# A change to a kernel

A Trainium2 kernel in Tile. Each change is traced through the code before it is run; then its result is given, and at the end why.

## The inputs

From the reference program:

~~~python
D_MODEL = 2048
BATCH = 1
SEQ = 512
DEPTH = 2
N_MIXERS = 2
GRID_W = 64
N_META = 16
NORM_EPS = 1e-6
ATTN_HEADS = 16
ATTN_KV_HEADS = 8
ATTN_GROUP = ATTN_HEADS // ATTN_KV_HEADS
ATTN_HEAD_DIM = 128
ATTN_WIDTH = ATTN_HEADS * ATTN_HEAD_DIM
ATTN_KV_WIDTH = ATTN_KV_HEADS * ATTN_HEAD_DIM
ATTN_IN = 2 * ATTN_WIDTH + 2 * ATTN_KV_WIDTH
Q_BLOCK = 128
ROPE_THETA = 10000.0
ROPE_AXIS_DIM = ATTN_HEAD_DIM // 2
GLA_HEADS = 4
GLA_KEY_DIM = D_MODEL // 2
GLA_VALUE_DIM = D_MODEL
GLA_HEAD_K = GLA_KEY_DIM // GLA_HEADS
GLA_HEAD_V = GLA_VALUE_DIM // GLA_HEADS
GLA_GATE_RANK = 16
GLA_GATE_NORMALIZER = 16.0
GLA_CHUNK = 64
GLA_IN = 2 * GLA_KEY_DIM + 2 * GLA_VALUE_DIM + 2 * GLA_GATE_RANK
N_ATTN_LAYERS = (DEPTH + 1) // 2
N_GLA_LAYERS = DEPTH // 2
kernel_name = "hybrid_attn_gla_interleaved_encoder"
_drawn_inputs = setup_inputs
def setup_inputs(seed: int = 0) -> dict:
    key = jax.random.key(seed)
    ks = jax.random.split(key, 13)
    f32 = jnp.float32
    nrm = lambda k, shape, scale: jax.random.normal(k, shape, f32) * scale
    return {
        "x": nrm(ks[0], (BATCH, SEQ, D_MODEL), 1.0),
        "meta_tokens": nrm(ks[1], (N_META, D_MODEL), 1.0),
        "pre_norm": 1.0 + nrm(ks[2], (DEPTH, D_MODEL), 0.02),
        "post_norm": 1.0 + nrm(ks[3], (DEPTH, D_MODEL), 0.02),
        "attn_w_in": nrm(ks[4], (N_ATTN_LAYERS, D_MODEL, ATTN_IN), D_MODEL ** -0.5),
        "attn_q_norm": 1.0 + nrm(ks[5], (N_ATTN_LAYERS, ATTN_HEAD_DIM), 0.02),
        "attn_k_norm": 1.0 + nrm(ks[6], (N_ATTN_LAYERS, ATTN_HEAD_DIM), 0.02),
        "attn_w_out": nrm(ks[7], (N_ATTN_LAYERS, ATTN_WIDTH, D_MODEL), ATTN_WIDTH ** -0.5),
        "gla_w_in": nrm(ks[8], (N_GLA_LAYERS, D_MODEL, GLA_IN), D_MODEL ** -0.5),
        "gla_gk_up": nrm(ks[9], (N_GLA_LAYERS, 2, GLA_GATE_RANK, GLA_KEY_DIM), GLA_GATE_RANK ** -0.5),
        "gla_gk_bias": nrm(ks[10], (N_GLA_LAYERS, 2, GLA_KEY_DIM), 0.1),
        "gla_o_norm": 1.0 + nrm(ks[11], (N_GLA_LAYERS, GLA_HEAD_V), 0.02),
        "gla_w_out": nrm(ks[12], (N_GLA_LAYERS, GLA_VALUE_DIM, D_MODEL), GLA_VALUE_DIM ** -0.5),
    }
def setup_inputs(seed=0):
    import zlib
    import numpy as np
    out = dict(_drawn_inputs(seed))
    spreads = {}
    factors = {'attn_k_norm': 2.782, 'gla_o_norm': 4.811}
    for name, (base, spread) in spreads.items():
        noise = np.random.default_rng([zlib.crc32(name.encode()), seed]).standard_normal(out[name].shape)
        drawn = base * np.exp(spread * noise) if base else spread * noise
        out[name] = __import__('jax').numpy.asarray(drawn.astype(out[name].dtype))
    for name, factor in factors.items():
        out[name] = (out[name] * factor).astype(out[name].dtype)
    return out
~~~

## The kernel

This version passes the check below. Parts that the changes do not touch are left out, as marked.

~~~python
import heapq
from itertools import chain
from contextlib import ExitStack
import concourse.bass as bass
import concourse.tile as tile
from concourse import bass_utils, mybir
from concourse.masks import make_identity
from concourse._compat import with_exitstack
F32 = mybir.dt.float32
F32R = mybir.dt.float32r
I32 = mybir.dt.int32
AF = mybir.ActivationFunctionType
ALU = mybir.AluOpType
AX = mybir.AxisListType
PSUM = bass.MemoryType.PSUM
DRAM = bass.MemoryType.DRAM
P = 128
D = 2048
KT = D // P
SEQ = 512
META = 16
T = SEQ + META
HALF = T // 2
EPS = 1e-6
HALVES = ((0, HALF), (HALF, T))
REAL = ((0, SEQ),)
HEADS = 16
KV = 8
# ... lines 29 to 35 stand in the diff
    def after(self, dt, fn):
        self.n += 1
        heapq.heappush(self.heap, (self.t + dt, self.n, fn))
    def pop(self):
        t, _, fn = heapq.heappop(self.heap)
        self.t = max(self.t, t)
        fn()
    def step(self, cost):
        end = self.t + cost
        while self.heap and self.heap[0][0] <= end:
            self.pop()
        self.t = max(self.t, end)
    def drive(self, gen):
        h = {"done": False}
        def go():
            try:
                dt = next(gen)
            except StopIteration:
                h["done"] = True
                return
            self.after(dt, go)
        self.after(0.0, go)
        return h
    def finish(self, *hs):
        while not all(h["done"] for h in hs):
# ... lines 61 to 66 left out
    ctx: ExitStack,
    tc: tile.TileContext,
    x, meta_tokens, pre_norm, post_norm, attn_w_in, attn_q_norm, attn_k_norm, attn_w_out,
    gla_w_in, gla_gk_up, gla_gk_bias, gla_o_norm, gla_w_out, rope_cos, rope_sin, out,
):
    nc = tc.nc
    V, A, G, PE = nc.vector, nc.scalar, nc.gpsimd, nc.tensor
    clk = Clock()
    def pool(stack, name, bufs=1, **kw):
        return stack.enter_context(tc.tile_pool(name=name, bufs=bufs, reuse_waits="tile", **kw))
    const = pool(ctx, "const")
    scratch = pool(ctx, "scratch", space=DRAM)
    upool = pool(ctx, "upool")
    wpool = pool(ctx, "wpool", 3)
    ps_p = pool(ctx, "ps_p", 3, space=PSUM)
# ... lines 82 to 88 stand in the diff
    with tc.high_priority():
        A.preload_act_table_set("natural_log_exp_and_others")
    ident = const.tile([P, P], F32, name="ident")
    make_identity(nc, ident)
    ones = const.tile([P, P], F32, name="ones")
    V.memset(ones, 1.0)
    ones_r = const.tile([P, P], F32R, name="ones_r")
    V.tensor_copy(ones_r, ones)
    cols = const.tile([P, P], F32, name="cols")
    def col(i):
        return cols[:, i:i + 1]
    PRE, POST, BIAS, ONORM, QN, KN = 0, 32, 64, 80, 84, 85
    uh = upool.tile([P, KT, T], F32R, name="uh")
    ul = upool.tile([P, KT, T], F32R, name="ul")
    def split(hi, lo, src):
        A.copy(hi, src)
        V.tensor_tensor(lo, src, hi.bitcast(F32), op=ALU.subtract)
    def rsqrt_inplace(t):
        A.activation(t, t, AF.Ln)
        A.activation(t, t, AF.Exp, scale=-0.5)
    def sigmoid(o, g):
        A.activation(o, g, AF.Exp, scale=-1.0)
        A.activation(o, o, AF.Ln, bias=1.0)
        A.activation(o, o, AF.Exp, scale=-1.0)
    def weights(src, ahead=AHEAD, queue=nc.sync, own=None):
        n = src.shape[-1]
        with tc.high_priority(ahead):
            raw = wpool.tile([P, 1024], F32, tag="wraw", name="wraw", bufs=2)
# ... lines 117 to 121 left out
    def three(ps, wh, wl, k, a, b, first, last):
        PE.matmul(ps, wh, uh[:, k, a:b], start=first, stop=False)
        PE.matmul(ps, wh, ul[:, k, a:b], start=False, stop=False)
        PE.matmul(ps, wl, uh[:, k, a:b], start=False, stop=last)
    def project(src, c0, parts, evac, last_k=None, ws=None):
        ws = ws or [weights(src[:, k0:k0 + 8, c0:c0 + P]) for k0 in (0, 8)]
        for a, b in parts:
            ps = ps_p.tile([P, 512], F32, tag="pp", name="pp")[:, :b - a]
            for k in range(KT):
                wh, wl = ws[k // 8]
                three(ps, wh[:, k % 8], wl[:, k % 8], k, a, b, k == 0, k == KT - 1)
                clk.step(3 * (b - a + 7) / 2400)
                if last_k and (a, b) == parts[-1]:
                    last_k(k)
            evac(ps, a, b)
    def group(srcs, accs, extra, ahead=AHEAD, halves=0, units=None):
        units = units or {}
        order = [(k, p) for p in (0, 1) for k in range(halves)] + [(k, None) for k in range(halves, KT)]
        for k, part in order:
# ... lines 141 to 145 left out
            for ps, i, off, a, b in accs:
                if part is not None and (a, b) != HALVES[part]:
# ... lines 148 to 152 left out
    T1, T3, T4, T2 = range(0, 4 * HALF, HALF)
    KH = KT // 2
    def combine(th, tl, xs, raw=None, n_raw=0, pace=2.4):
# ... lines 156 to 161 left out
        for k in range(KH):
            x = xs[k % len(xs)]
            u = [t[:, k:k + KH + 1:KH].bitcast(F32) for t in (uh, ul)]
            if k >= n_raw:
                V.tensor_tensor(x.rearrange("p (j t) -> p j t", j=2), *u, op=ALU.add)
            q = x.rearrange("p (j t) -> p j t", j=4)
            V.tensor_tensor(q[:, 0:2], q[:, 1::2], q[:, 0:2], op=ALU.subtract)
            V.tensor_tensor(q[:, 3], q[:, 3], q[:, 0], op=ALU.subtract)
            V.tensor_tensor(q[:, 2], q[:, 2], q[:, 3], op=ALU.subtract)
            split(th[:, k], tl[:, k], x)
            load(k + len(xs))
            yield pace
    def seven(src, c, ys, th, tl, free, ps_x):
        def quarter(t, i, j):
            with tc.high_priority(AHEAD + 200):
                nc.sync.dma_start(out=t.rearrange("p (k n) -> p k n", n=P),
                                  in_=src[:, j * KH:(j + 1) * KH, c + i * P:c + (i + 1) * P])
            return t
        def parts(raw):
            with tc.high_priority(AHEAD):
                hi = wpool.tile([P, 1024], F32R, tag="whi", name="whi")
                lo = wpool.tile([P, 1024], F32R, tag="wlo", name="wlo")
# ... lines 184 to 190 stand in the diff
                ps = ps_x.tile([P, 512], F32, tag="x", name="px")[:, :HALF]
            bh, bl = b
            for k in range(KH):
                PE.matmul(ps, w[0][:, k], bh[:, k], start=k == 0 and not more, stop=False, skip_group_check=more)
                PE.matmul(ps, w[0][:, k], bl[:, k], start=False, stop=False, skip_group_check=more)
                PE.matmul(ps, w[1][:, k], bh[:, k], start=False, stop=k == KH - 1,
                          skip_group_check=more)
                clk.step(3 * (HALF + 7) / 2400)
            return ps
        def add(o, ps, y):
            with tc.high_priority(AHEAD + 100):
                V.tensor_tensor(o, ps, y, op=ALU.add)
        def of_u(j, n):
            a, b = HALVES[n]
            return [t[:, j * KH:(j + 1) * KH, a:b] for t in (uh, ul)]
        def of_t(o):
            return [t[:, :, o:o + HALF] for t in (th, tl)]
        a11, a21, a22, s, a12, spare = free
        for t, i, j in ((a11, 0, 0), (a12, 0, 1), (a21, 1, 0), (a22, 1, 1)):
            quarter(t, i, j)
        y1, y2 = ys
        l, r = slice(0, HALF), slice(HALF, T)
        w1 = parts(a11)
        w6 = parts(a12)
        sums(s, a21, a22, ALU.add)
        sums(a21, a11, a21)
        sums(a11, s, a11)
        w2 = parts(a11)
        p1 = ps_p.tile([P, 512], F32, tag="pp", name="pp")[:, :HALF]
        product(w1, of_u(0, 0), p1)
        A.copy(y1[:, l], p1)
        add(y1[:, l], product(w6, of_u(1, 0)), y1[:, l])
        product(w2, of_t(T2), p1, True)
        A.copy(y1[:, r], p1)
        p5 = product(parts(s), of_t(T1))
        A.copy(y2[:, r], p5)
        sums(a11, a12, a11)
        product(parts(a21), of_t(T3), p1, True)
        add(y2[:, r], p1, y2[:, r])
        product(parts(a11), of_u(1, 1), p5, True)
        add(y1[:, r], p5, y1[:, r])
        product(parts(a22), of_t(T4), p1, True)
        A.copy(y2[:, l], p1)
        return [spare, a21, a12, a11, s, a22]
    w_in0 = attn_w_in[0].rearrange("(k p) n -> p k n", p=P)
# ... lines 236 to 238 left out
    TOK = [(t, t * P, P if t < 4 else META) for t in range(5)]
# ... lines 240 to 243 left out
    erow = c0.tile([P, T], F32, name="erow")
    rcol = c0.tile([P, 5], F32, name="rcol")
    def take(wcol):
        qws.append(qws.pop(0))
# ... lines 248 to 253 left out
    def rotate(qw, qs):
# ... lines 255 to 257 left out
        G.tensor_tensor(qw, qw, cos, op=ALU.mult)
        G.tensor_tensor(qs, qs, sin, op=ALU.mult)
        G.tensor_tensor(qw, qw, qs, op=ALU.add)
    def rope(qw, sq, outs, steps):
        rotate(qw, wk.tile([P, T], F32, tag="qs", name="qs"))
        sh = wk.tile([P, T], F32R, tag="sh", name="sh", bufs=1)
        sl = wk.tile([P, T], F32R, tag="sl", name="sl", bufs=1)
        split(sh, sl, sq)
        f = sq
        def sums(a, b):
# ... lines 268 to 270 left out
            with tc.high_priority(AHEAD):
                V.scalar_tensor_tensor(f[:, a:b], ps, 1.0 / P, erow[:, a:b], op0=ALU.mult, op1=ALU.add)
        def late():
# ... lines 274 to 277 left out
        for step, part in zip(steps, HALVES):
            clk.after(step, lambda part=part: sums(*part))
        clk.after(steps[2], late)
    def qk_tiles(p, n):
        kh, kl = [p.tile([P, T], F32R, name=f"k{w}{n}") for w in "hl"]
        qh, ql = [p.tile([P, 2 * T], F32R, name=f"q{w}{n}") for w in "hl"]
        outs = ([(kh, kl, 0, T)], [(qh[:, :T], ql[:, :T], 0, T)],
                [(qh[:, Q1:], ql[:, Q1:], 0, SEQ), (qh[:, T:Q1], ql[:, T:Q1], SEQ, T)])
        return (qh, ql, kh, kl), outs
    Q1 = T + META
    qws = [c0.tile([P, T], F32, name=f"qw{i}") for i in range(3)]
    vt = c0.tile([P, T], F32, name="vt")
# ... lines 290 to 293 left out
    ps_t = pool(st, "ps_t", 2, space=PSUM)
    rows = sp.tile([P, P], F32, name="rows")
    rows0 = sp.tile([KT, P], F32, name="rows0")
    G.memset(rows, 0.0)
    nc.sync.dma_start(out=rows0, in_=pre_norm[0].rearrange("(r p) -> r p", p=P))
    xt = sp.tile([P, 4, D], F32, name="xt")
    xm = sp.tile([META, D], F32, name="xm")
# ... lines 301 to 304 left out
    raw0, raw1 = [wpool.tile([P, 1024], F32, tag="wraw", name="wraw", bufs=2) for _ in range(2)]
    unit0 = {(i, 0): [wpool.tile([P, 1024], F32R, tag=t, name=t) for t in ("whi", "wlo")] for i in range(2)}
    def load_w(i, k, m, queue=nc.sync):
        raw, c, n = ((raw0, 2048, P), (raw1, 0, 256))[i]
        queue.dma_start(out=raw[:, k * n:(k + m) * n].rearrange("p (k n) -> p k n", n=n),
                        in_=w_in0[:, k:k + m, c:c + n])
    def split_w(i, k, m):
# ... lines 312 to 314 left out
        if i and k == 0:
            G.tensor_copy(hi, raw[:, c])
            G.tensor_tensor(lo, raw[:, c], hi.bitcast(F32), op=ALU.subtract)
# ... lines 318 to 329 left out
    warm = ps_t.tile([P, 512], F32, tag="t", name="warm")
    for _ in range(13):
        PE.matmul(warm[:, :P], ones_r, ones_r, start=True, stop=True)
    accs, banks = [], []
    for i, (si, off) in enumerate(((0, 0), (1, 0), (1, P))):
        for j, (a, b) in enumerate(HALVES):
# ... lines 336 to 341 left out
            accs.append((ps, si, off, a, b))
            banks.append((i, ps, a, b))
    with tc.high_priority():
        ct = accs[-1][0]
        PE.transpose(ct[:, :KT], rows0, ident[:KT, :KT])
        pre0 = sp.tile([P, KT], F32, name="pre0")
        A.copy(pre0, ct[:, :KT])
# ... lines 349 to 354 left out
    def meta():
        mt = ps_t.tile([P, 512], F32, tag="t", name="mt")[:, :KT * META].rearrange("p (k m) -> p k m", m=META)
        for k in range(KT):
            PE.transpose(mt[:, k], xm[:, k * P:(k + 1) * P], ident[:META, :META])
        h0m = sp.tile([P, KT, META], F32, name="h0m")
        V.tensor_copy(h0m, mt)
        nc.gpsimd.dma_start(out=h0_d[:, :, SEQ:].rearrange("k p m -> p k m"), in_=h0m)
        um = sp.tile([P, KT, META], F32, name="um")
        V.tensor_tensor(um, h0m, pre0.unsqueeze(2).broadcast_to([P, KT, META]), op=ALU.mult)
# ... lines 364 to 367 left out
    def start_k(k):
        pt = ps_t.tile([P, 512], F32, tag="t", name="pt")
        for t in range(4):
            PE.transpose(pt[:, t * P:(t + 1) * P], xs[t][:, k * P:(k + 1) * P], ident)
# ... lines 372 to 374 left out
        h0 = s2.tile([P, SEQ], F32, tag="h0", name="h0", bufs=6)
        A.copy(h0, pt)
        nc.gpsimd.dma_start(out=h0_d[k][:, :SEQ], in_=h0)
        if k >= 4 and todo:
            square(*todo.pop(0), pt)
        if k >= 8 and todo:
            square(*todo.pop(0), None)
    todo = [(q, t) for q in range(4) for t in range(5)]
    def square(q, t, pt):
        n, c = TOK[t][2], q * 512
        xq, total = xs[t][:, c:c + 512], ssq[:n, t, q:q + 1]
        if pt is not None:
            A.activation(pt[:n], xq, AF.Square, accum_out=total)
        else:
            junk = s2.tile([P, 512], F32, tag="junk", name="junk", bufs=1)[:n]
# ... lines 390 to 409 left out
    group([(w_in0, 2048, P), (w_in0, 0, 256)], accs, start, 0, halves=3,
          units={(i, 0): [t.rearrange("p (k n) -> p k n", n=n) for t in unit0[i, 0]] for i, n in ((0, P), (1, 256))})
    ct = ps_t.tile([P, 512], F32, tag="t", name="ct")
    PE.transpose(ct[:, :P], rows, ident)
    V.tensor_copy(cols, ct[:, :P])
    V.tensor_scalar(col(QN), col(QN), SCALE, None, op0=ALU.mult)
    for i, ps, a, b in banks:
        A.copy(qws[i][:, a:b], ps)
    V.reduce_sum(ss, ssq, axis=AX.X)
    V.tensor_scalar(ss, ss, 1.0 / D, EPS, op0=ALU.mult, op1=ALU.add)
    V.tensor_copy(rcol, ss)
    rsqrt_inplace(rcol)
    mrow = [ps_t.tile([P, 512], F32, tag="t", name="mrow") for _ in range(2)]
    for t, c, n in TOK:
        dg = s2.tile([P, P], F32, tag="dg", name="dg", bufs=5)
        V.tensor_scalar(dg, ident, ss[:, t:t + 1], None, op0=ALU.mult)
        PE.matmul(mrow[0][:, c:c + n] if t < 4 else mrow[1][:, :n], ones, dg[:, :n], start=True, stop=True)
    V.tensor_copy(rrow[:, :SEQ], mrow[0])
    V.tensor_copy(rrow[:, SEQ:], mrow[1][:, :META])
    V.tensor_scalar(erow, rrow, EPS, None, op0=ALU.mult)
# ... lines 430 to 436 left out
    th, tl = [ta.tile([P, KH, 4 * HALF], F32R, name=f"t0{w}") for w in "hl"]
    quarters = [ta.tile([P, 4 * HALF], F32, name=f"x0{i}") for i in range(4)]
    yp = pool(la, "yp0")
    fr = pool(la, "fr0")
    ps_t = pool(ps0, "ps_t0", 2, space=PSUM)
    ps_x = pool(la, "ps_x0", 3, space=PSUM)
    def first_group():
        for qw, w in zip(qws, (KN, QN, QN)):
# ... lines 445 to 447 left out
            for a, b in HALVES:
                parts = fr.tile([P, 2, HALF], F32R, tag="qs", name="shl")
                sh, sl = parts[:, 0], parts[:, 1]
                split(sh, sl, sq[:, a:b])
                yield 4.4
                ps = ps_t.tile([P, 512], F32, tag="t", name="ssq")[:, :HALF]
                PE.matmul(ps, ones_r, sh, start=True, stop=False)
                PE.matmul(ps, ones_r, sl, start=False, stop=True)
                V.scalar_tensor_tensor(sq[:, a:b], ps, 1.0 / P, erow[:, a:b], op0=ALU.mult, op1=ALU.add)
                yield 0.2
            rotate(qw, fr.tile([P, T], F32, tag="qs", name="qs"))
            rsqrt_inplace(sq)
            yield 9.4
            V.tensor_tensor(qw, qw, sq, op=ALU.mult)
            yield 0.4
    def y_tiles():
        return [yp.tile([P, T], F32, tag=f"y{i}", name=f"y{i}") for i in range(2)]
    built = clk.drive(combine(th, tl, quarters))
    for h in range(3):
        y = yp.tile([P, T], F32, tag=f"y{h % 2}", name="y")
        project(w_in0, 4096 + h * P, HALVES, lambda ps, a, b: A.copy(y[:, a:b], ps))
        nc.gpsimd.dma_start(out=g_d[h], in_=y)
        if h == 1:
# ... lines 471 to 485 stand in the diff
    ps_s = pool(ps0, "ps_s", space=PSUM)
    ps_o = pool(ps0, "ps_o", space=PSUM)
    wk = pool(l0, "wk0", 2)
    pk = pool(l0, "pk0")
    qks = [qk_tiles(pk, i) for i in range(2)]
    for qw, outs in zip(qws, qks[0][1]):
        for hi, lo, a, b in outs:
            split(hi, lo, qw[:, a:b])
# ... lines 494 to 513 stand in the diff
                PE.transpose(ps[:, t * P:(t + 1) * P], vt[:, t * P:(t + 1) * P], ident)
            for t in range(4):
                pst = ps[:, t * P:(t + 1) * P]
                A.activation(vh[:, t, :], pst, AF.Copy, scale=rcol[:, t:t + 1])
                V.scalar_tensor_tensor(vl[:, t, :], pst, rcol[:, t:t + 1], vh[:, t, :].bitcast(F32),
                                       op0=ALU.mult, op1=ALU.subtract)
            pm = ps_t.tile([P, 512], F32, tag="t", name="vpm")[:META, :P]
            PE.transpose(pm, vt[:, SEQ:T], ident)
            rm = rcol[:META, 4:5]
            A.activation(vm[0:META], pm, AF.Copy, scale=rm)
# ... lines 524 to 548 stand in the diff
            nc.gpsimd.dma_start(out=og_d[h], in_=og)
    def silu(gr):
        gs = wa.tile([P, T], F32, tag="gs", name="gs", bufs=2)
        sigmoid(gs, gr)
        G.tensor_tensor(gs, gs, gr, op=ALU.mult)
        return gs
    def gate(h, last_k=None):
        gr = wa.tile([P, T], F32, tag="gr", name="gr", bufs=2)
# ... lines 557 to 563 stand in the diff
            PE.matmul(s[:, i], ql, kh[:, a:b], start=False, stop=False)
            PE.matmul(s[:, i], qh, kl[:, a:b], start=False, stop=True)
        mx = wa.tile([P, 1], F32, tag="mx", name="mx")[:n]
        sm = wa.tile([P, 1], F32, tag="sm", name="sm")[:n]
        V.reduce_max(mx, s, axis=AX.XY, negate=True)
# ... lines 569 to 585 stand in the diff
            A.copy(pmt[:, c:c + m], pm[:, qc:qc + m])
            V.tensor_tensor(pmt[64:, c:c + m], pm[64:, qc:qc + m], pmt[64:, c:c + m].bitcast(F32), op=ALU.subtract)
    def p_tiles():
        ph = wa.tile([P, 4, 272], F32R, tag="ph", name="ph")
# ... lines 590 to 596 stand in the diff
        for t in range(4):
            PE.matmul(o, vh[:, t, :], ph[:, t, :n], start=(t == 0), stop=False)
# ... lines 599 to 644 stand in the diff
            nxt = qkv(g + 1)
# ... lines 646 to 652 stand in the diff
        if g + 1 < KV:
            clk.finish(att, stored)
            qk, vv = nxt
            held = o_sb
    clk.finish(stored)
    last_gs = [gate(14)]
    slots = qws + [vt] + [wk.tile([P, T], F32, tag=tag, name="ogr") for tag in ("qs", "sq")]
    NS = len(slots)
    def load_og(k):
        if k < 14:
            nc.sync.dma_start(out=slots[k % NS], in_=og_d[k])
    def reload(k):
        if k < 14:
            og = slots[k % NS]
        else:
            if k == 14:
                clk.finish(att)
            og = o_sb[k - 14]
# ... lines 671 to 676 left out
    last_gs.append(gate(15, lambda k: reload(k - 10) if 10 <= k < 10 + EARLY else None))
    accs0, banks0 = [], []
    for m in range(2):
        for j, (a, b) in enumerate(HALVES):
            ps = (ps_t.tile([P, 512], F32, tag="t", name="po") if m and j else
                  ps_p.tile([P, 512], F32, tag="pp", name="pp"))[:, :b - a]
            accs0.append((ps, 0, m * P, a, b))
            banks0.append((m, ps, a, b))
    group([(w_out0, 0, 256)], accs0, lambda k, _: reload(k) if k >= EARLY else None)
# ... lines 686 to 691 left out
    G.memset(ups.bitcast(F32), 0.0)
    la = ExitStack()
    yp = pool(la, "yp", 2)
    quarters = [yp.tile([P, 4 * HALF], F32, name=f"x{i}", bufs=1) for i in range(2)]
    acc = yp.tile([P, T], F32, name="acc", bufs=1)
    sx = ExitStack()
    xp = pool(sx, "xp")
    th, tl = [xp.tile([P, KH, 4 * HALF], F32R, name=f"s{w}") for w in "hl"]
    xs = quarters + [xp.tile([P, 4 * HALF], F32, name=f"xs{i}") for i in range(2)]
    def y_tile(i):
        return yp.tile([P, T], F32, tag=f"y{i}", name=f"y{i}")
    def outgoing(m, y, a, b):
        if m == 0:
            A.activation(acc[:, a:b], y[:, a:b], AF.Square)
        else:
            sq = xp.tile([P, T], F32, tag="sq", name="sq", bufs=2)[:, :b - a]
            A.activation(sq, y[:, a:b], AF.Square)
            G.tensor_tensor(acc[:, a:b], acc[:, a:b], sq, op=ALU.add)
        if b == T:
            nc.gpsimd.dma_start(out=y_d[m], in_=y)
    ys = [y_tile(i) for i in range(2)]
    for m, ps, a, b in banks0:
        A.copy(ys[m][:, a:b], ps)
        outgoing(m, ys[m], a, b)
    ps0.close()
    ps_x = pool(sx, "ps_x2", 4, space=PSUM)
    built = clk.drive(combine(th, tl, xs, og_d, 6, 3.0))
    for m in range(2, 5):
        y = y_tile(m % 2)
        def plain(ps, a, b):
            A.copy(y[:, a:b], ps)
            outgoing(m, y, a, b)
        project(w_out0, m * P, HALVES, plain)
    clk.finish(built)
    free = [wpool.tile([P, 1024], F32, tag="wraw", name="wraw", bufs=2) for _ in range(2)]
    free += [q[:, :1024] for q in xs]
    for m in range(5, KT - 3, 2):
        ys = [y_tile(i) for i in range(2)]
        free = seven(w_out0, m * P, ys, th, tl, free, ps_x)
        for i in range(2):
            outgoing(m + i, ys[i], 0, T)
# ... lines 733 to 735 left out
    t2 = pool(tr, "t2", 2)
    hs = [tp.tile([P, T], F32, name=f"h{k}") for k in range(KT)]
    for m in range(KT - 3):
        clk.after(6.0 + 1.25 * m, lambda m=m: nc.gpsimd.dma_start(out=hs[m], in_=y_d[m]))
# ... lines 740 to 743 left out
    G.memset(wl.bitcast(F32), 0.0)
    for d in range(2):
        split(wl[:, :, d * 32:d * 32 + 16], wl[:, :, 64 + d * 32:80 + d * 32], wr[:, :, d * 16:d * 16 + 16])
    for t in lrs:
        G.memset(t.bitcast(F32), 0.0)
    fold = tp.tile([P, 64], F32, name="fold")
    for r in (0, 64):
        V.tensor_copy(fold[r:r + 64], ident[r:r + 64, r:r + 64])
    def squares(m, ps, a, b):
        A.copy(hs[m][:, a:b], ps)
        sq = t2.tile([P, HALF], F32, tag="sq", name="sq")
        A.activation(sq, ps, AF.Square)
        if m < KT - 1:
            G.tensor_tensor(acc[:, a:b], acc[:, a:b], sq, op=ALU.add)
        return sq
    ps_g = pool(tr, "ps_g1", space=PSUM)
    ps_t = pool(tr, "ps_t1", space=PSUM)
    def mean_rsqrt(row, parts, a, b):
        ps = ps_t.tile([P, 512], F32, tag="t", name="ssq")[:, :b - a]
        for i, p in enumerate(parts):
            PE.matmul(ps, ones, p, start=(i == 0), stop=(i == len(parts) - 1))
        V.tensor_scalar(row[:, a:b], ps, 1.0 / D, EPS, op0=ALU.mult, op1=ALU.add)
        rsqrt_inplace(row[:, a:b])
    rings = [q[:, i * HALF:(i + 1) * HALF] for q in quarters for i in range(4)]
    def ring():
        rings.append(rings.pop(0))
        return rings[-1]
    def residual(k, a, b):
# ... lines 772 to 775 left out
        V.tensor_tensor(h, h, h0, op=ALU.add)
        A.activation(hi, h, AF.Copy, scale=col(PRE + KT + k))
        V.scalar_tensor_tensor(ul[:, k, a:b], h, col(PRE + KT + k), hi.bitcast(F32), op0=ALU.mult, op1=ALU.subtract)
    accs1, banks1 = [], []
    for i in range(2):
        for a, b in HALVES:
            ps = ps_g.tile([P, 512], F32, name=f"g{i}{a}")[:, :b - a]
            accs1.append((ps, 0, i * P, a, b))
            banks1.append((i, ps, a, b))
    plr = [(ps_p.tile([P, 512], F32, tag="pp", name="plr")[:, :b - a], a, b) for a, b in HALVES]
    def low_products():
        for k, part in behind:
            for ps, a, b in plr[slice(None) if part is None else slice(part, part + 1)]:
# ... lines 789 to 792 left out
    def low_rank(k, part):
        ahead(1)
        low_products()
        behind.append((k, part))
        if part != 0 and k % 4 == 3:
            for i, t in enumerate((2, 3, 4)):
                clk.after(1.2 + 0.8 * i, lambda t=t: token_major(k - 3, t))
    s1 = tp.tile([P, 5, 4], F32, name="s1")
    V.memset(s1, 1.0)
    def token_major(k, t):
        _, c, n = TOK[t]
        turn[0] += 1
        ps = (ps_p.tile([P, 512], F32, tag="pp", name="ht") if turn[0] % 2 and spare[0] else
              ps_t.tile([P, 512], F32, tag="t", name="ht"))[:n]
        for j in range(4):
            PE.transpose(ps[:, j * P:(j + 1) * P], hs[k + j][:, c:c + n], ident)
        hb = t2.tile([P, 512], F32, tag="hb", name="hb", bufs=4)[:n]
        A.activation(hb, ps, AF.Square, accum_out=s1[:n, t, k // 4:k // 4 + 1])
        if t < 4:
            A.copy(hb, ps)
            nc.gpsimd.dma_start(out=h1_d[t][:, k * P:(k + 4) * P], in_=hb)
    turn, spare = [0], [True]
    def evac(ps, a, b):
        sq = squares(m, ps, a, b)
        if m == KT - 1:
            if a == 0:
                clk.after(3.5, lambda: mean_rsqrt(r0, [acc[:, a:b], sq], a, b))
                clk.after(5.0, lambda: side.append(clk.drive(residuals())))
            else:
                clk.after(3.2, lambda: mean_rsqrt(r0, [acc[:, a:b], sq], a, b))
    TAIL, NB = 3, 10
    side = []
    tasks = [(k, a, b) for a, b in HALVES for k in range(KT)]
    def ahead(n):
        for _ in range(n):
            if tasks:
                residual(*tasks.pop(0))
    def residuals():
        for k in range(KT):
            ahead(1)
            yield 0.6
            if k % 4 == 3:
                for t in range(2):
                    clk.after(3.2 + t, lambda k=k, t=t: token_major(k - 3, t))
            yield 0.6
    own = [None] * 3 + [[tp.tile([P, 1024], F32R, name=f"own{i}{w}") for w in "hl"] for i in range(3)]
    kept = {}
    for part in HALVES:
        for m in range(KT - TAIL, KT):
# ... lines 842 to 844 left out
            project(w_out0, m * P, (part,), evac, ws=kept[m])
# ... lines 846 to 849 left out
    def y_tiles():
        return [yp.tile([P, T], F32, tag=f"y{i}", name=f"y{i}") for i in range(2)]
    ys = y_tiles()
    for i, ps, a, b in banks1:
        A.copy(ys[i][:, a:b], ps)
    lt = r0
    def second_norm():
        V.reduce_sum(r1col, s1, axis=AX.X)
        V.tensor_scalar(r1col, r1col, 1.0 / D, EPS, op0=ALU.mult, op1=ALU.add)
        rsqrt_inplace(r1col)
        rows4 = ps_t.tile([P, 512], F32, tag="t", name="mrow")
        for t, c, n in TOK:
            dg = ring()[:, :P]
            V.tensor_scalar(dg, ident, r1col[:, t:t + 1], None, op0=ALU.mult)
            ps = rows4[:, c:c + n] if t < 4 else ps_p.tile([P, 512], F32, tag="pp", name="mrow")[:, :n]
            PE.matmul(ps, ones, dg[:, :n], start=True, stop=True)
        A.copy(r1row[:, :SEQ], rows4)
        A.copy(r1row[:, SEQ:], ps)
        for ps, a, b in plr:
            V.tensor_tensor(lt[:, a:b], ps, r1row[:, a:b], op=ALU.mult)
    def to_dram(n, c, scale, parts):
        y = yp.tile([P, T], F32, tag=f"y{n % 2}", name="y")
# ... lines 872 to 875 left out
        project(w_in1, c, parts, evac)
    clk.after(5.0, second_norm)
    to_dram(0, 1024, 1.0, HALVES)
    for a, b in HALVES:
        ps = ps_t.tile([P, 512], F32, tag="t", name="lrf")[:64, :b - a]
        PE.matmul(ps, fold, lt[:, a:b], start=True, stop=True)
        for d in range(2):
            pd, t = ps[d * 32:d * 32 + 16], lrs[d]
            A.copy(t[0:16, a:b], pd)
            A.copy(t[32:48, a:b], pd)
# ... lines 886 to 890 left out
    ps_x = pool(la, "ps_x1", 3, space=PSUM)
    th, tl = [ta.tile([P, KH, 4 * HALF], F32R, name=f"t{w}") for w in "hl"]
    quarters += [ta.tile([P, 4 * HALF], F32, name=f"x{i}") for i in range(2, 4)]
    def up_rows(h, ur):
        ur = ur.rearrange("p (d n) -> p d n", d=2)
        nc.sync.dma_start(out=ur, in_=gla_gk_up[0, :, :, h * 256:(h + 1) * 256].rearrange("d r n -> r d n"))
        yield 4.0
        A.copy(ups[0:16], ur)
        A.copy(ups[64:80], ur)
        V.tensor_tensor(ups[32:48], ur, ups[0:16].bitcast(F32), op=ALU.subtract)
    def token_rows(ys, vc):
        c = slice(vc * P, (vc + 2) * P)
        for ts in ((0, 1), (2, 3), (4,)):
            yield 3.2
            ps = ps_v.tile([P, 512], F32, tag="v", name="vps")
            for n, t in enumerate(ts):
                _, a, m = TOK[t]
                for i in range(2):
                    PE.transpose(ps[:m, (2 * n + i) * P:(2 * n + i + 1) * P], ys[i][:, a:a + m], ident)
            for n, t in enumerate(ts):
                m = TOK[t][2]
                st = sa.tile([P, 256], F32, tag="st", name="st", bufs=4)[:m]
                A.activation(st, ps[:m, n * 256:(n + 1) * 256], AF.Copy, scale=r1col[:m, t:t + 1])
                nc.gpsimd.dma_start(out=v_d[t][:m, c], in_=st)
    built = clk.drive(combine(th, tl, quarters))
    clk.drive(up_rows(0, sa.tile([16, SEQ], F32, name="ur", bufs=1)))
    clk.drive(token_rows(ys, 0))
    to_dram(1, 1024 + P, 1.0, HALVES)
# ... lines 919 to 921 left out
    free = [wpool.tile([P, 1024], F32, tag="wraw", name="wraw", bufs=2) for _ in range(2)]
    free += [q[:, :1024] for q in quarters]
    for vc in range(2, 14, 2):
        ys = y_tiles()
        free = seven(w_in1, 2048 + vc * P, ys, th, tl, free, ps_x)
        clk.drive(token_rows(ys, vc))
# ... lines 928 to 939 left out
    G.affine_select(out=mask_f, in_=ones, pattern=[[1, P]], compare_op=ALU.is_ge, fill=0.0, base=0, channel_multiplier=-1)
    G.affine_select(out=mask_b, in_=ones, pattern=[[-1, P]], compare_op=ALU.is_gt, fill=0.0, base=0, channel_multiplier=1)
# ... lines 942 to 948 left out
    for t in am + [vm]:
        G.memset(t.bitcast(F32), 0.0)
# ... lines 951 to 956 left out
    gs = cg.tile([P, 4, SEQ], F32, name="gs")
# ... lines 958 to 961 left out
    def gates(h):
        if h:
            yield from up_rows(h, g2.tile([P, SEQ], F32, tag="gr", name="ur", bufs=1)[:16])
        yield 2.0
        one = ones[:, 0:1].broadcast_to([P, SEQ])
        for d in range(2):
            parts = HALVES if d == 0 else REAL
            n = T if d == 0 else SEQ
            for i in range(2):
                z = g2.tile([P, T], F32, tag="vt" if h == d == 0 else "z", name="z", bufs=1)[:, :n]
                e = g2.tile([P, T], F32, tag="e", name="e", bufs=1)[:, :n]
                for a, b in parts:
                    ps = ps_m.tile([P, 512], F32, tag="m", name="pz")[:, :b - a]
                    PE.matmul(ps, ups[:, d, i * P:(i + 1) * P], lrs[d][:, a:b], start=True, stop=True)
                    A.activation(z[:, a:b], ps, AF.Identity, bias=col(BIAS + d * 8 + h * 2 + i))
                    yield 1.8 if h else 2.5
                A.activation(e, z, AF.Abs)
                A.activation(e, e, AF.Exp, scale=-1.0)
                A.activation(e, e, AF.Ln, bias=1.0)
                V.scalar_tensor_tensor(z, z, 0.0, e, op0=ALU.min, op1=ALU.subtract)
                if d == 0:
                    V.tensor_tensor_scan(bf[:, i, :SEQ], one, z[:, :SEQ], 0.0, op0=ALU.mult, op1=ALU.add)
                    V.tensor_tensor_scan(bf[:, i, SEQ:], one[:, :META], z[:, SEQ:], 0.0, op0=ALU.mult, op1=ALU.add)
                else:
                    V.tensor_tensor_scan(bb[:, i, 1:], one[:, 1:], z[:, :SEQ - 1], 0.0, op0=ALU.mult, op1=ALU.add)
                yield 2.0
# ... lines 988 to 993 left out
    def decayed(src, b, cc, j, sgn, c, n, what):
        full = {"q": 256, "k": P, "km": META}[what]
        e = g2.tile([P, 2, full], F32, tag=f"e{what}", name=f"e{what}", bufs=3 if what == "q" else 2)[:, :, :n]
        if cc is None:
            A.activation(e, b[:, :, c:c + n], AF.Exp, scale=sgn / 16.0)
        else:
            for i in range(2):
                A.activation(e[:, i], b[:, i, c:c + n], AF.Exp, scale=sgn / 16.0,
                             bias=cc[:, i, j, 1:2] if sgn > 0 else cc[:, i, j, 0:1])
# ... lines 1003 to 1012 left out
    def scores(h, slot):
        kf = kfs[h % 2]
        todo = []
        for half in range(2):
            i0 = half * 256
            todo.append((half, "m", 4, i0, 256, True))
            for j in range(4):
                f, b = i0 + 256 > j * P, (j + 1) * P > i0
                lo_i = max(i0, j * P)
                if f:
                    todo.append((half, "f", j, lo_i, i0 + 256 - lo_i, not b))
                if b:
                    todo.append((half, "b", j, i0, min(i0 + 256, (j + 1) * P) - i0, True))
        prev, pend = None, {}
        for item in todo + [None]:
            if item is not None:
                half, d, j, c, n, last = item
                if d == "m":
                    made = (decayed(kf, bf, cf, 4, -1.0, SEQ, META, "km"), decayed(qf, bf, None, 4, 1.0, c, n, "q"))
                    yield 1.5
# ... lines 1033 to 1036 left out
            yield slot / 2
            if prev is not None:
                (half_, d_, j_, c_, n_, last_), (kk, qq) = prev
                if d_ == "m":
                    ps = ps_s.tile([P, 512], F32, tag="s", name="sm")[:META, :256]
                    matmuls(ps, kk, qq)
                    A.copy(am[half_][0:META], ps)
                    A.copy(am[half_][32:32 + META], ps)
                    V.tensor_tensor(am[half_][64:64 + META], ps, am[half_][0:META].bitcast(F32), op=ALU.subtract)
                else:
                    ps = ps_s.tile([P, 512], F32, tag="s", name="ss")[:, c_ - 256 * half_:c_ - 256 * half_ + n_]
                    matmuls(ps, kk, qq)
                    pend[d_] = ps
                    if last_:
                        f, b = pend.pop("f", None), pend.pop("b", None)
                        src = f if b is None else b
                        if f is not None and b is not None:
                            at = g2.tile([P, 256], F32, tag="at", name="at", bufs=1)
                            if j_ * P == 256 * half_:
                                A.copy(at, f)
                                V.copy_predicated(at[:, :P], mask_b.bitcast(I32), b)
                            else:
                                A.copy(at, b)
# ... lines 1060 to 1062 left out
            yield slot / 2
            prev = (item, made) if item is not None else None
    def outputs(h, slot):
        for half in range(2):
            i0 = half * 256
            ogs = [g2.tile([P, 2, 256], F32, tag="eq", name="og", bufs=3) for _ in range(2)]
            acc = g2.tile([P, 512], F32, tag="acc", name="acc", bufs=1)
            for d2 in range(2):
                o = ps_o.tile([P, 2, 256], F32, tag="o", name="o")
                for dd in range(2):
# ... lines 1073 to 1078 left out
                    if dd == 0:
                        yield slot / 2
# ... lines 1081 to 1083 left out
                else:
                    sq = g2.tile([P, T], F32, tag="e", name="sq", bufs=1)[:, :512]
                    A.activation(sq, of, AF.Square)
                    V.tensor_tensor(acc, acc, sq, op=ALU.add)
                V.tensor_tensor(ogs[d2], o, gs[:, 2 * d2:2 * d2 + 2, i0:i0 + 256], op=ALU.mult)
# ... lines 1089 to 1104 left out
    def value_tile(h, i):
        vt = g2.tile([P, T], F32, tag="vt", name="vt", bufs=1)
        project(w_in1, 2048 + h * 512 + i * P, HALVES, lambda ps, a, b: A.copy(vt[:, a:b], ps))
        dv = slice(i * P, (i + 1) * P)
        def late():
# ... lines 1110 to 1117 left out
        def later():
            pm = ps_m.tile([P, 512], F32, tag="m", name="vpm")[:META, :P]
# ... lines 1120 to 1127 left out
    def load_v(h):
# ... lines 1129 to 1133 left out
        for t in range(0, 5, ts):
            m = TOK[t][2]
            vt = g2.tile([P, T], F32, tag="vt", name="vt", bufs=1)
            if t < 4:
                vt = vt[:, :512].rearrange("p (t n) -> p t n", t=ts)
                nc.gpsimd.dma_start(out=vt, in_=v_d[t:t + ts, :, c].rearrange("t p n -> p t n"))
            else:
                vt = vt[:m, :n]
# ... lines 1142 to 1189 left out
    have, done = [False] * G_HEADS, [False] * G_HEADS
    sc = clk.drive(heads())
    for h in range(G_HEADS):
# ... lines 1193 to 1206 left out
        for i in range(1 if h == 1 else 0, 4):
            if h == G_HEADS - 1 and i == 3:
                clk.finish(sc)
                slots1 = [kf[:, i, :SEQ] for kf in kfs for i in range(2)] + [qf[:, 0], qf[:, 1]]
                slots1.append(g2.tile([P, T], F32, tag="z", name="ogr", bufs=1)[:, :SEQ])
                slots1.append(g2.tile([P, T], F32, tag="vt", name="ogr", bufs=1)[:, :SEQ])
# ... lines 1213 to 1242 left out
    banks.append(ps_s.tile([P, 512], F32, tag="s", name="pf"))
# ... lines 1244 to 1258 left out
        A.activation(junk, ps, AF.Square, accum_out=ss[:, t, n:n + 1])
# ... lines 1260 to 1265 left out
        A.activation(r, r, AF.Ln, scale=1.0 / D, bias=eps)
        A.activation(r, r, AF.Exp, scale=-0.5)
# ... lines 1268 to 1271 left out
    for t, ps in enumerate(banks):
# ... lines 1273 to 1284 left out
def _rope_tables():
    import numpy as np
    pos = np.arange(SEQ)
    inv = np.float32(10000.0) ** (-np.arange(0, 64, 2, dtype=np.float32) / np.float32(64))
# ... lines 1289 to 1294 left out
def kernel(**inputs):
# ... lines 1296 to 1304 left out
    for name, a in given:
        arrays[f"in_{name}_dram"] = a
        args.append(nc.dram_tensor(f"in_{name}_dram", a.shape, _mybir.dt.from_np(a.dtype), kind="ExternalInput").ap())
    for i, (shape, dtype) in enumerate(_OUTS):
        dt = _mybir.dt.from_np(_np.dtype(dtype))
        args.append(nc.dram_tensor(f"out_{i}_dram", shape, dt, kind="ExternalOutput").ap())
# ... lines 1311 to 1314 left out
~~~

## The check

Each version is built for the chip and then run in the instruction-level simulator with its race detector on. The run must end, and the outputs must be finite and agree with the reference within bounds. A version can fail by a data race, a semaphore race, a deadlock, NaN or inf, wrong values, a read of memory that it has not written, or a refusal by the build. The simulator fills memory that was never written with NaN and refuses most reads of bytes that still belong to an earlier tile. Tile gives a tile its slot at its first write; tiles of one tag take their slots in the order in which the code first writes them, while other ready work may be reordered; a deadlock over slots is found when the kernel is built. The race detector takes semaphore waits and drains, with what follows from them, as order. Queue order serves between TensorE's matmuls and transposes, except in the row-tile case below; on another engine it does not order a compute instruction's write after an earlier compute instruction's read, whatever the distance. It also counts as data races, when nothing orders them, two engines on one PSUM bank and 32-partition quadrant, reads included; two matmuls from different row tiles of one tiling mode into one bank and quadrant; and two Pool instructions in which different Q7 cores both read or both write the same 16 partitions, the cores being counted from each operand's start partition. A wait on an engine's compute instruction covers its earlier compute instructions. Most reads of SBUF or PSUM bytes last written under another tensor's name are refused, padding included.

## Change 1, to the kernel above

~~~diff
--- before.py
+++ after.py
@@ -29,7 +29,7 @@
 G_HEADS = 4
 SCALE = 128 ** -0.5
 AHEAD = 400
-SLOTS = (3.6, 3.4, 3.8, 3.8, 3.8, 3.8, 3.8, 3.5)
+SLOTS = (2.9,) * 7 + (3.2,)
 class Clock:
     def __init__(self):
         self.t, self.n, self.heap = 0.0, 0, []
@@ -82,7 +82,8 @@
     h0_d = scratch.tile([KT, P, T], F32, name="h0_d")
     og_d = scratch.tile([KT, P, T], F32, name="og_d")
     h1_d = scratch.tile([4, P, D], F32, name="h1_d")
-    g_d = scratch.tile([13, P, T], F32, name="g_d")
+    g_d = scratch.tile([21, P, T], F32, name="g_d")
+    r_d = scratch.tile([KV, 2, T], F32, name="r_d")
     kq_d = scratch.tile([4, P, T], F32, name="kq_d")
     v_d = scratch.tile([5, P, D], F32, name="v_d")
     y_d = scratch.tile([13, P, T], F32, name="y_d")
@@ -184,7 +185,7 @@
                 split(hi, lo, raw)
             return [t.rearrange("p (k n) -> p k n", n=P) for t in (hi, lo)]
         def sums(o, a, b, op=ALU.subtract):
-            with tc.high_priority(AHEAD):
+            with tc.high_priority(90):
                 V.tensor_tensor(o, a, b, op=op)
         def product(w, b, ps=None, more=False):
             if ps is None:
@@ -471,15 +472,18 @@
             nc.gpsimd.dma_start(out=cos, in_=rope_cos)
             nc.gpsimd.dma_start(out=sin, in_=rope_sin)
     project(w_in0, 3072, HALVES, lambda ps, a, b: A.copy(vt[:, a:b], ps))
+    y = yp.tile([P, T], F32, tag="y1", name="y")
+    project(w_in0, 3072 + P, HALVES, lambda ps, a, b: A.copy(y[:, a:b], ps))
+    nc.gpsimd.dma_start(out=g_d[14], in_=y)
     clk.finish(built)
     free = [wpool.tile([P, 1024], F32, tag="wraw", name="wraw", bufs=2) for _ in range(2)]
     free += [q[:, :1024] for q in quarters]
     first = clk.drive(first_group())
-    for h in range(3, 13, 2):
+    for c, n in [(4096 + h * P, h) for h in range(3, 13, 2)] + [(3072 + g * P, 13 + g) for g in (2, 4, 6)]:
         ys = y_tiles()
-        free = seven(w_in0, 4096 + h * P, ys, th, tl, free, ps_x)
+        free = seven(w_in0, c, ys, th, tl, free, ps_x)
         for i in range(2):
-            nc.gpsimd.dma_start(out=g_d[h + i], in_=ys[i])
+            nc.gpsimd.dma_start(out=g_d[n + i], in_=ys[i])
     clk.finish(first)
     clk.flush()
     la.close()
@@ -494,20 +498,25 @@
     pb = pool(l0, "pb0")
     wa = pool(l0, "wa0", 2)
     NP = 3
-    REP = 80
-    pn_bufs = [pb.tile([P, T + 96], F32, name=f"pn{i}") for i in range(NP)]
+    REP = 96
+    pn_bufs = [pb.tile([P, SEQ + 96], F32, name=f"pn{i}") for i in range(NP)]
     for t in pn_bufs:
         G.memset(t, 0.0)
     vm_bufs = [pb.tile([REP, P], F32R, name=f"vm{i}") for i in range(2)]
     for t in vm_bufs:
         G.memset(t.bitcast(F32), 0.0)
+    sel = qks[0][0][2][:REP, :P]
+    def make_sel():
+        pick = erow[:REP, :1]
+        V.tensor_tensor(pick, ident[:REP, META:META + 1], ident[:REP, 64 + META:65 + META], op=ALU.add)
+        V.tensor_scalar(sel, ones[:REP], pick, None, op0=ALU.mult)
     n_pn = [0]
     def values(g):
         vh = wa.tile([P, 4, P], F32R, tag="vh", name="vh")
         vl = wa.tile([P, 4, P], F32R, tag="vl", name="vl")
         vm = vm_bufs[g % 2]
         if g:
-            project(w_in0, 3072 + g * P, HALVES, lambda ps, a, b: A.copy(vt[:, a:b], ps))
+            clk.after(4.0, lambda: nc.sync.dma_start(out=vt, in_=g_d[13 + g]))
         def late():
             ps = ps_t.tile([P, 512], F32, tag="t", name="vps")
             for t in range(4):
@@ -524,25 +533,40 @@
             A.activation(vm[64:64 + META], pm, AF.Copy, scale=rm)
             V.scalar_tensor_tensor(vm[32:32 + META], pm, rm, vm[0:META].bitcast(F32),
                                    op0=ALU.mult, op1=ALU.subtract)
-        clk.after(1.2 if g else 2.0, late)
+        clk.after(13.0 if g else 2.0, late)
         return vh, vl, vm
     def qkv(g):
         qk, outs = qks[g % 2]
-        vv = values(g) if g == 1 else None
+        vv = values(g)
         for i, c in enumerate((2048 + g * P, 2 * g * P, (2 * g + 1) * P)):
             qw, sq, evac = take(col(KN if i == 0 else QN))
             project(w_in0, c, HALVES, evac)
             rope(qw, sq, outs[i], (4.0, 8.8, 9.8))
-        return qk, vv or values(g)
+        return qk, vv
+    def inverse(h):
+        rb = wa.tile([P, T], F32, tag="rb", name="rb", bufs=1)
+        nc.sync.dma_start(out=rb, in_=r_d[h // 2, h % 2:h % 2 + 1, :].broadcast_to([P, T]))
+        return rb
+    def divided(gs, rb):
+        by = gs[:, :SEQ].rearrange("p (t q) -> p t q", t=4)
+        G.tensor_tensor(by, by, rb[:, :SEQ].rearrange("p (q t) -> p t q", t=4), op=ALU.mult)
+        G.tensor_tensor(gs[:, SEQ:], gs[:, SEQ:], rb[:, SEQ:], op=ALU.mult)
+    def inverses(g, rs):
+        nc.sync.dma_start(out=r_d[g, :, :SEQ].rearrange("a (p t) -> p a t", t=4),
+                          in_=rs[:, :8].rearrange("p (a t) -> p a t", a=2))
+        for a in range(2):
+            nc.sync.dma_start(out=r_d[g, a, SEQ:].unsqueeze(1), in_=rs[a * META:(a + 1) * META, 8:9])
     def stored_gates(hs, held):
         grs = [wa.tile([P, T], F32, tag="gr", name="gr") for _ in hs]
         for gr, h in zip(grs, hs):
             nc.sync.dma_start(out=gr, in_=g_d[h])
         yield 6.0
         for gr, h in zip(grs, hs):
+            rb = inverse(h)
             yield 5.0
             V.tensor_tensor(gr, gr, rrow, op=ALU.mult)
             gs = silu(gr)
+            divided(gs, rb)
             yield 4.0
             og = held[h % 2]
             V.tensor_tensor(og, og, gs, op=ALU.mult)
@@ -557,7 +581,7 @@
         project(w_in0, 4096 + h * P, HALVES,
                 lambda ps, a, b: V.tensor_tensor(gr[:, a:b], ps, rrow[:, a:b], op=ALU.mult), last_k)
         return silu(gr)
-    def softmax(n, qh, ql, kh, kl):
+    def softmax(n, qh, ql, kh, kl, inv):
         s = ps_s.tile([P, 2, 512], F32, tag="s", name="s")[:n, :, :HALF]
         for i, (a, b) in enumerate(HALVES):
             PE.matmul(s[:, i], qh, kh[:, a:b], start=True, stop=False)
@@ -569,17 +593,19 @@
         pn = pn_bufs[n_pn[0] % NP][:n]
         n_pn[0] += 1
         A.activation(pn[:, :T].rearrange("p (a b) -> p a b", a=2), s, AF.Exp, bias=mx, accum_out=sm)
-        V.reciprocal(sm, sm)
-        V.tensor_scalar(pn[:, :SEQ], pn[:, :SEQ], sm, None, op0=ALU.mult)
-        V.tensor_scalar(pn[:, T:].rearrange("p (r m) -> p r m", r=3)[:, :, :META],
-                        pn[:, SEQ:T].unsqueeze(1).broadcast_to([n, 3, META]), sm, None, op0=ALU.mult)
+        tail = pn[:, SEQ:].rearrange("p (r m) -> p r m", r=3)
+        A.activation(tail[:, 1:, :META], s[:, 1, HALF - META:].unsqueeze(1).broadcast_to([n, 2, META]), AF.Exp, bias=mx)
+        if inv is None:
+            V.reciprocal(tail[:, ::2, META], sm.broadcast_to([n, 2]))
+        else:
+            V.reciprocal(inv[:n], sm)
         return pn
     def transposed(pn, n, puts):
         pt = ps_t.tile([P, 512], F32, tag="t", name="pT").rearrange("p (t q) -> p t q", t=4)
         for t in range(4):
             PE.transpose(pt[:, t, :n], pn[:, t * P:(t + 1) * P], ident[:n, :n])
         pm = ps_t.tile([P, 512], F32, tag="t", name="pTm")[:REP]
-        PE.transpose(pm[:, :n], pn[:, T:T + REP], ident[:n, :n])
+        PE.transpose(pm[:, :n], pn[:, SEQ:], ident[:n, :n])
         for (ph, pl, pmt), qc, c, m in puts:
             A.copy(ph[:, :, c:c + m], pt[:, :, qc:qc + m])
             V.tensor_tensor(pl[:, :, c:c + m], pt[:, :, qc:qc + m], ph[:, :, c:c + m].bitcast(F32), op=ALU.subtract)
@@ -590,7 +616,7 @@
         pl = wa.tile([P, 4, 272], F32R, tag="pl", name="pl")
         pmt = wa.tile([REP, 272], F32R, tag="pmt", name="pmt")
         return ph, pl, pmt
-    def weighted(pts, c, n, vv, o_sb):
+    def weighted(pts, c, n, vv, o_sb, divide):
         ph, pl, pmt = pts
         vh, vl, vm = vv
         o = ps_o.tile([P, 512], F32, tag="o", name="o")[:, :n]
@@ -599,46 +625,58 @@
             PE.matmul(o, vh[:, t, :], pl[:, t, :n], start=False, stop=False)
             PE.matmul(o, vl[:, t, :], ph[:, t, :n], start=False, stop=False)
         PE.matmul(o, vm, pmt[:, :n], start=False, stop=True)
-        A.copy(o_sb[:, c:c + n], o)
-    def attention(qk, vv, o_sb, slot):
+        if not divide:
+            A.copy(o_sb[:, c:c + n], o)
+            return
+        sums = ps_t.tile([P, 512], F32, tag="t", name="sums")[:, :n]
+        PE.matmul(sums, sel, pmt[:, :n], start=True, stop=True)
+        A.copy(o_sb[:, c:c + n], sums)
+        V.tensor_tensor(o_sb[:, c:c + n], o, o_sb[:, c:c + n], op=ALU.mult)
+    def attention(g, qk, vv, o_sb, slot):
         qh, ql, kh, kl = qk
         q0 = (0, Q1)
-        todo = []
-        for a in range(2):
-            pts = [None]
-            todo += [(P, q0[a] + t * P, [(pts, 0, t * P, P)], [(pts, 0, 256, a)] if t else [], t == 0)
-                     for t in range(2)]
-        late = [[None], [None]]
-        todo.append((2 * META, SEQ, [(late[a], a * META, 256, META) for a in range(2)], [], True))
-        for a in range(2):
-            todo += [(P, q0[a] + 256 + t * P, [(late[a], 0, t * P, P)], [(late[a], 256, 272, a)] if t else [], False)
-                     for t in range(2)]
+        last = g == KV - 1
+        rs = None if last else wa.tile([P, 9], F32, tag="rs", name="rs")
+        early, late = [[[None], [None]] for _ in range(2)]
+        def tile_of(a, t):
+            cell, end = (late, 272) if t > 1 else (early, 256)
+            t2 = t % 2
+            done = t2 and not (t > 1 and a == 0)
+            return (P, q0[a] + t * P, [(cell[a], 0, t2 * P, P)], [(cell[a], 256 * (t > 1), end, a)] if done else [],
+                    [] if t2 else [cell[a]], a * 4 + t)
+        todo = [tile_of(0, t) for t in range(4)]
+        todo.append((2 * META, SEQ, [(late[a], a * META, 256, META) for a in range(2)], [(late[0], 256, 272, 0)],
+                     [late[1]], 8))
+        first = tile_of(1, 2)
+        todo += [first[:4] + ([],) + first[5:], tile_of(1, 3), tile_of(1, 0), tile_of(1, 1)]
         prev = None
         for item in todo + [None]:
             if item is not None:
-                n, c, puts, ends, fresh = item
-                pn = softmax(n, qh[:, c:c + n], ql[:, c:c + n], kh, kl)
+                n, c, puts, ends, fresh, i = item
+                pn = softmax(n, qh[:, c:c + n], ql[:, c:c + n], kh, kl, None if last else rs[:, i:i + 1])
             yield slot / 2
             if prev is not None:
-                n_, _, puts_, ends_, fresh_ = prev[0]
-                if fresh_:
-                    for cell, *_ in puts_:
-                        cell[0] = p_tiles()
+                n_, _, puts_, ends_, fresh_, _ = prev[0]
+                for cell in fresh_:
+                    cell[0] = p_tiles()
                 transposed(prev[1], n_, [(cell[0], qc, cc, m) for cell, qc, cc, m in puts_])
                 for cell, cc, m, a in ends_:
-                    clk.after(slot * 1.1, lambda cell=cell, cc=cc, m=m, a=a: weighted(cell[0], cc, m, vv, o_sb[a]))
+                    clk.after(slot * 1.1, lambda cell=cell, cc=cc, m=m, a=a:
+                              weighted(cell[0], cc, m, vv, o_sb[a], last))
             yield slot / 2
             prev = (item, pn) if item is not None else None
-        yield 0.0
+        if not last:
+            inverses(g, rs)
+        yield slot * 0.65
     def o_tiles():
         return [wa.tile([P, T], F32, tag="o", name="o_sb", bufs=4) for _ in range(2)]
     qk, vv = qks[0][0], values(0)
     held = None
     for g in range(KV):
         o_sb = o_tiles()
-        att = attention(qk, vv, o_sb, SLOTS[g])
-        lead = iter({0: [3.0], 1: [6.0]}.get(g, []))
-        att = clk.drive(chain(lead, att))
+        if g == KV - 1:
+            clk.after(10.5, make_sel)
+        att = clk.drive(chain(iter([3.0]), attention(g, qk, vv, o_sb, SLOTS[g])))
         gates = [] if g == 0 else [2 * g - 2, 2 * g - 1]
         stored = clk.drive(stored_gates([h for h in gates if h < 13], held))
         if g + 1 < KV:
@@ -646,7 +684,9 @@
         for h in gates:
             if h < 13:
                 continue
+            rb = inverse(h)
             gs = gate(h)
+            divided(gs, rb)
             og = held[h % 2]
             V.tensor_tensor(og, og, gs, op=ALU.mult)
             nc.gpsimd.dma_start(out=og_d[h], in_=og)
~~~

### Trace

1. The diff, hunk by hunk.
 - `SLOTS` shortens the emission times of the attention generator.
 - `g_d` grows from 13 to 21 rows; DRAM `r_d` is [8, 2, 528].
 - `sums` in `seven` takes priority 90 instead of 400.
 - V head 1 is projected into tag `y1` and stored in `g_d[14]`. Three more `seven` calls store V heads 2 to 7.
 - `pn` is 608 columns, not 624. `REP` is 96, which reaches `vm`, `pmt` and `pm`. `sel` is carved from `qks[0]`'s `kh`, with `pick` in `erow`.
 - `values` loads `vt` by DMA; `inverse`, `divided` and `inverses` are new, with tags `rb` (1 buffer) and `rs` (2).
 - `softmax` leaves rows unnormalised, `weighted` divides only for the last group, and `attention` is reordered.
 - The main loop adds `make_sel`, a 3.0 lead for every group, and `rb` around `gate`.

2. V storage. The list gives (c, n) = (3072+2P, 15), (3072+4P, 17), (3072+6P, 19), and each call stores `n + i`. Heads 2..7 therefore land in rows 15..20 and head 1 in row 14. `values` reads `g_d[13 + g]`, so g=1 reads 14 and g=7 reads 20. Row 13 is never read, and 20 is inside 21. The new `y` uses tag `y1` after h=1 used it; its evac runs inside `project`, so the lambda sees the right `y`.

3. Priority of `sums`. Does a lower priority break `a11`, which is split, overwritten and split again? These are tracked reads and writes of one buffer, and the `whi`/`wlo` first writes keep code order. Priority moves only ready work.

4. `values` timing. The `vt` DMA is emitted at +4.0 and `late` at +13.0, while `qkv` takes three projections of 32 × 0.339 = 10.84, so both fall inside it. For g=0 `late` is at 2.0, before the 4.0 reload of `vt` for g=1. `vm_bufs[g % 2]` was last used by attention(g-2). Was its last `weighted` emitted by then? It is put at 1.1 slots after the last `transposed`; the generator then yields 0.5 and 0.65, or 1.15 slots, before `clk.finish(att, stored)` can return.

5. `pn` layout. Exp fills columns 0..527. `tail` is 512..607 as 3 × 32; `tail[:, 1:, :META]` is 544..559 and 576..591, from `s[:, 1, 248:264]`, which is keys 512..527. The gaps hold the `G.memset` zeros. After the transpose, rows 0, 32 and 64 start the three copies, matching `vm` rows (hi, lo, hi). `pmt[64:]` is 32 partitions from 64, turned into the residual. A 96-row K is covered by `vm`'s memset.

6. Last group. `tail[:, ::2, META]` is columns 528 and 592, rows 16 and 80 of `pm`. Row 16 of `pmt` is the high part and row 80 the residual. `vm` rows 16 and 80 stay zero, so the value product does not see them. `pick` adds identity columns 16 and 80; `sel.T @ pmt` puts hi + lo on all 128 partitions. The final multiply has one PSUM input, `o`, with `o_sb` in SBUF, which fits the Trainium skill's limit of one PSUM tensor input on VectorE.

7. Is `sel` written before use and after `kh`'s last use? Group 7 uses `qks[1]`; group 6's score matmuls were emitted before `clk.finish`. `make_sel` is at t0+10.5. The first `weighted` of group 7 follows: item 0 at 3.0, item 1 at 6.2, its `transposed` at 3 + 2.5 × 3.2 = 11.0, then +3.52 = 14.52. `erow`'s last printed readers, the rope sums of `qkv(7)`, come at most 8.8 after that call ended, which is no later than t0+8.8. So 10.5 falls between. No `qkv(8)` rewrites `kh`.

8. Reordered tiles. The order is (0,0), (0,1), (0,2), (0,3), meta, (1,2), (1,3), (1,0), (1,1). `early[0]` is made at the first and ends at the second; `late[0]` is made at the third and ends at meta with 272 columns. `late[1]` is made at meta, kept by `first[:4] + ([],)`, and ends at (1,3). `early[1]` is made at (1,0). With two buffers, can `late[1]` wait on a reader emitted later? `early[0]`'s `weighted` is emitted 1.1 slots after (0,1), three slots before meta is transposed. `late[0]`'s comes 1.1 slots after meta, before `early[1]` three slots on. Every wait points to earlier code. Head 1's queries are first read at 3 + 4 × 2.9 = 14.6, after its `late` at 9.8.

9. Inverses. Column a·4+t of `rs` holds query t·128+p. `(p t)` stores it at p·4+t, and `divided` reads `(q t) -> p t q`, so position q·4+t meets token t·128+q. Meta rows 0..15 and 16..31 of column 8 are the two heads, as `qh[:, 512:544]` orders them. Columns 0..7 are written on 128 rows and only 32 rows of column 8 are read. `inverses(g)` is emitted before the final yield; `inverse` for h=2g-2 and 2g-1 reads group g-1. Heads 14 and 15 take no `rb`, having been divided in step 6.

10. One `rb` slot at g=7. `inverse(13)` is emitted at t0 and `inverse(12)` at t0+6 inside gate 13's projection. The second load waits for `divided(gs, rb)` of head 13. Does that wait on head 12? The projection ends at 10.84, before the stored generator resumes at 11.0, so head 13's `gs` and `divided` come first. Its weight loads were emitted before the second `rb` load. No cycle.

11. PSUM. `sums` is a third user of the two `ps_t` slots. `o` waits for it, but the older `ps_t` tiles are released by copies into P tiles whose slots earlier `weighted` calls free. No loop forms. The extra Exp on `s` is one more tracked reader before the next score matmul.

12. Space, bytes per partition, in the attention phase: constants 2048, `uh`/`ul` 67584, `wpool` 32768, `c0` with `cos` and `sin` about 16928 (assuming `rrow`, `cos`, `sin` at 2112 each), `wk0` 12672, `pk0` 25344, `pb0` 8320, `wa0` 47040 with `rb` 2112 and `rs` 128. The sum is 212704 against about 212,800. It fits by about 100, but some allocations are in omitted lines, so the total is not certain.

13. Weighing. No race, unwritten read or wrong index was found. The riskiest new access is `sel` over a live `kh` with `pick` over `erow`, closed by `clk.after(10.5, make_sel)` between 8.8 and 14.52. The remaining doubt is the SBUF total, which would be a build refusal. The forecast is a pass.

Verdict before the run: it passes the check (chance of passing: 80 in 100).

### Result

The version passed the check. It also gave the right result on a Trainium2 chip.

## Why change 1 passed

A near version read memory that it had not written, or went out of bounds:

~~~text
RuntimeError: Attempt to read data for sbuf tensor o_sb_3267 (id: 275) accessed memory that's potentially conflicting with
  - t0l_751 (line 438, id: 78)
~~~

From that version to this one:

~~~diff
--- before.py
+++ after.py
@@ -643,5 +643,5 @@
             t2 = t % 2
             done = t2 and not (t > 1 and a == 0)
-            return (P, q0[a] + t * P, [(cell[a], 0, t2 * P, P)], [(cell[a], end - 256, end, a)] if done else [],
+            return (P, q0[a] + t * P, [(cell[a], 0, t2 * P, P)], [(cell[a], 256 * (t > 1), end, a)] if done else [],
                     [] if t2 else [cell[a]], a * 4 + t)
         todo = [tile_of(0, t) for t in range(4)]
@@ -668,5 +668,5 @@
         if not last:
             inverses(g, rs)
-        yield 0.0
+        yield slot * 0.65
     def o_tiles():
         return [wa.tile([P, T], F32, tag="o", name="o_sb", bufs=4) for _ in range(2)]
~~~

The change reorders attention and passes three of a group's four `weighted` calls their columns through `tile_of`. `(cell[a], 256 * (t > 1), end, a)` unpacks to start `cc` and width `m`. So early tiles fill columns 0..255 of `o_sb[a]` and `late[1]`, with start 256 and width 272, fills 256..527. `late[0]` gets the same span from the meta item's literal `(late[0], 256, 272, 0)`. All 528 columns are written before `V.tensor_tensor(og, og, gs, op=ALU.mult)` reads the whole tile.

The near version had `end - 256`. For the early cells that is still 0, but for `late[1]` it is 16: the copy covers 16..287, of which the copy for `early[1]`, emitted two slots later, overwrites 16..255, and 288..527 of head 1's `o_sb` stay unwritten. The message fits: a read of an `o_sb` tile met bytes of the earlier `t0l`. The gate multiply is the likely reader, since the message does not name it. A late write alone in a reused slot would more likely have shown an older `o_sb`. The deciding rule is the check's: most reads of bytes last written under another tensor's name are refused.

The trace in hindsight. The forecast was right. Steps 4 to 10 decided it, but none tested the output columns. Step 8 followed `early[0]`, `late[0]` and `late[1]` to their ends and noted "ends at meta with 272 columns", without working out that `late[1]` starts at 256 and ends at 527, which is where the near version broke. Step 8 is also false in "three slots before meta is transposed": meta's transpose comes three slots after that of (0,1), so a `weighted` 1.1 slots after (0,1) precedes it by 1.9. The order claimed still holds. Step 12 assumed sizes for `rrow`, `cos` and `sin` from left-out lines; its sum recounts to 212704, and the pass settles that the build finds space. Step 13 ranked `sel` riskiest, and the pass bears out its timing.

To carry over. When a change reorders tiles and computes an output slice from a tuple, unpack it as start and width for every cell, and check that the slices together cover each column that is later read.
